# A change to a kernel

A Trainium2 kernel in raw Bass. Each change is traced through the code before it is run; then its result is given, and at the end why.

## The inputs

From the reference program:

~~~python
D_MODEL = 1024
BATCH = 1
SEQ = 256
DEPTH = 1
D_MIX = D_MODEL
D_POOL = D_MIX // 2
POOL_WINDOWS = (2, 4, 8, 16)
N_POOL_GROUPS = len(POOL_WINDOWS)
POOL_GROUP = D_POOL // N_POOL_GROUPS
D_ATTN = D_MIX - D_POOL
HEAD_DIM = 64
N_HEADS = D_ATTN // HEAD_DIM
DILATED_PATTERNS = ((128, 1), (512, 4), (2048, 16))
Q_BLOCK = 128
N_EXPERTS = 32
TOP_K = 4
D_EXPERT = D_MODEL
SWIGLU_LIMIT = 7.0
SWIGLU_ALPHA = 1.702
EPS = 1e-5
NEG_INF = -1e30
kernel_name = 'hybrid_pool_dilated_attn_moe'
_drawn_inputs = setup_inputs
def setup_inputs(seed: int = 0) -> dict:
    key = jax.random.key(seed)
    ks = jax.random.split(key, 14)
    f32 = jnp.float32
    d_in = D_POOL + 3 * D_ATTN
    nrm = lambda k, shape, scale: jax.random.normal(k, shape, f32) * scale
    return {
        'x': nrm(ks[0], (BATCH, SEQ, D_MODEL), 1.0),
        'g_mix': 1.0 + nrm(ks[1], (DEPTH, D_MODEL), 0.02),
        'w_in': nrm(ks[2], (DEPTH, D_MODEL, d_in), D_MODEL ** -0.5),
        'w_pool': nrm(ks[3], (DEPTH, N_POOL_GROUPS, POOL_GROUP, POOL_GROUP), POOL_GROUP ** -0.5),
        'pool_scale': 1.0 + nrm(ks[4], (DEPTH, D_POOL), 0.02),
        'w_out': nrm(ks[5], (DEPTH, D_MIX, D_MODEL), D_MIX ** -0.5),
        'g_ffn': 1.0 + nrm(ks[6], (DEPTH, D_MODEL), 0.02),
        'w_router': nrm(ks[7], (DEPTH, D_MODEL, N_EXPERTS), D_MODEL ** -0.5),
        'b_router': nrm(ks[8], (DEPTH, N_EXPERTS), 0.01),
        'w_gu': nrm(ks[9], (DEPTH, N_EXPERTS, D_MODEL, 2 * D_EXPERT), D_MODEL ** -0.5),
        'b_gu': nrm(ks[10], (DEPTH, N_EXPERTS, 2 * D_EXPERT), 0.01),
        'w_down': nrm(ks[11], (DEPTH, N_EXPERTS, D_EXPERT, D_MODEL), D_EXPERT ** -0.5),
        'b_down': nrm(ks[12], (DEPTH, N_EXPERTS, D_MODEL), 0.01),
        'g_final': 1.0 + nrm(ks[13], (D_MODEL,), 0.02),
    }
def setup_inputs(seed=0):
    import zlib
    import numpy as np
    out = dict(_drawn_inputs(seed))
    spreads = {}
    factors = {'b_gu': 8.0, 'b_down': 8.0, 'g_final': 2.745}
    for name, (base, spread) in spreads.items():
        noise = np.random.default_rng([zlib.crc32(name.encode()), seed]).standard_normal(out[name].shape)
        drawn = base * np.exp(spread * noise) if base else spread * noise
        out[name] = __import__('jax').numpy.asarray(drawn.astype(out[name].dtype))
    for name, factor in factors.items():
        out[name] = (out[name] * factor).astype(out[name].dtype)
    return out
~~~

## The kernel

This version passes the check below. Parts that the changes do not touch are left out, as marked.

~~~python
from contextlib import ExitStack
import concourse.bass as bass
import numpy as np
from concourse import mybir
F32 = mybir.dt.float32
F32R = mybir.dt.float32r
I32 = mybir.dt.int32
U32 = mybir.dt.uint32
ALU = mybir.AluOpType
ACT = mybir.ActivationFunctionType
AX = mybir.AxisListType
P = 128
T, D = 256, 1024
TT = T // P
DC = D // P
# ... lines 16 to 20 left out
E, K, FE = 32, 4, 1024
LIMIT, ALPHA, EPS = 7.0, 1.702, 1e-5
NEG = -1e30
SLOTS = 64
# ... lines 25 to 33 left out
PAIRS = E // 2
ROUND_TRIPLES = (6, 5, 5, 0)
MORE = sum(ROUND_TRIPLES)
_AT, _n = {}, 0
for _name, _w in (("ident", P), ("earlier", P), ("ones", P), ("slots", SLOTS), ("experts", E),
                  ("limits", 4), ("triples", 4), ("lncount0", P), ("lncount1", 2 * P), ("invcount", 4 * PAD),
                  ("fold", E)):
# ... lines 41 to 43 left out
def constants():
# ... lines 45 to 49 left out
    put("ident", np.eye(P))
    put("earlier", r[:, None] < r[None, :])
    put("ones", np.ones((P, P)))
    put("fold", np.tile(np.eye(E), (P // E, 1)))
    put("slots", np.tile(np.arange(SLOTS) + 1, (P, 1)))
    put("experts", np.tile(np.arange(E), (P, 1)))
    put("triples", np.tile(ROUND_TRIPLES, (P, 1)))
    put("limits", np.tile([SLOTS, 2 * SLOTS, 3 * SLOTS, T], (P, 1)))
    diff = np.arange(T)[:, None] - np.arange(T)[None, :]
# ... lines 59 to 64 left out
def hybrid_layer(nc, x, g_mix, w_in, w_pool, pool_scale, w_out, g_ffn, w_router, b_router,
                 w_gu, b_gu, w_down, b_down, g_final, consts, out):
    KB = 1024
    with ExitStack() as ctx:
# ... lines 69 to 73 left out
        def at(name, shape, dt, off):
            size = 4
            for s in shape[1:]:
                size *= s
            assert off + size <= arena_bytes, (name, off, size)
            return nc.alloc_sbuf_tensor_at(name, shape, dt, offset=base + off)
        W = PAD + T
# ... lines 81 to 84 left out
        xT = at("xT", [P, DC, 2, SLOTS], F32, 168 * KB)
        gu = at("gu", [P, FE], F32, 172 * KB)
# ... lines 87 to 97 left out
        disp = at("disp", [P, TT, 2, SLOTS], F32, 192 * KB + 256)
# ... lines 99 to 113 left out
        hTh = at("hTh", [P, DC, T], F32R, 168 * KB)
        hTl = at("hTl", [P, DC, T], F32R, 176 * KB)
# ... lines 116 to 119 left out
        mixh = [at("mixh0", [P, DC // 2, T], F32R, 168 * KB), at("mixh1", [P, DC // 2, T], F32R, 176 * KB)]
        mixl = [at("mixl0", [P, DC // 2, T], F32R, 172 * KB), at("mixl1", [P, DC // 2, T], F32R, 180 * KB)]
        pooled = at("pooled", [P, 4, T], F32, 64 * KB)
        wpool = at("wpool", [P, 4, P], F32, 68 * KB)
        wsA = at("wsA", [P, 4, W], F32, 70 * KB)
        wsB = at("wsB", [P, 3, W], F32, 70 * KB + 16 * W)
        sm1 = at("sm1", [P, H, 2 * P], F32, 77 * KB + 512)
        sm0 = at("sm0", [P, H, P], F32, 85 * KB + 512)
        uT = at("uT", [P, 4, W], F32, 184 * KB)
        qT = at("qT", [P, 4, T], F32, 188 * KB + 256)
# ... lines 130 to 136 stand in the diff
        weighted = at("weighted", [P, TT, K, E], F32, 183 * KB)
        top = [0]
        def small(name, shape, dt=F32):
            size = 4
            for s in shape[1:]:
                size *= s
            top[0] += (size + 31) // 32 * 32
            return at(name, shape, dt, top[0] - (size + 31) // 32 * 32)
        top[0] = 197 * KB + 4 * TT * H * (HD + 1)
        cst = small("cst", [P, N_CONST])
        wrt = small("wrt", [P, DC, E])
        rsb = small("rsb", [P, T])
        brt = small("brt", [P, E])
# ... lines 150 to 154 left out
        gT = small("gT", [P, DC])
# ... lines 156 to 160 left out
        top[0] = 197 * KB
        lg = small("lg", [P, TT, E])
# ... lines 163 to 169 left out
        mask = small("mask", [P, TT, E])
        comb = small("comb", [P, TT, E])
        ssqh = small("ssqh", [P, 2])
        rank = small("rank", [P, TT, E])
        most = small("most", [P, 1])
        over = small("over", [P, 4])
        nover = small("nover", [P, 1])
        further = small("further", [P, 1], I32)
        cpair = small("cpair", [P, TT, 2])
        rpair = small("rpair", [P, TT, 2])
        biasT = small("biasT", [P, 2 * DC, E])
        assert top[0] <= 197 * KB + 4 * TT * H * (HD + 1)
        ps = ctx.enter_context(nc.psum_tensor("ps", [P, 8, 512], F32))
        GU = (0, 2)
        Y = (4, 5)
        M = (6, 7)
        ATT = (6, 7, 4, 5)
        def c_(name, rows=P):
            lo, hi = _AT[name]
            return cst[0:rows, lo:hi]
        def bc(ap, *dims):
            return ap.broadcast_to(list(dims))
        x_loaded = [sem(f"x_loaded{b}") for b in range(DC // 2)]
        half_used = sem("half_used")
        halves_loaded = [sem(f"halves_loaded{r}") for r in range(2)]
        early_loaded, extra_loaded = sem("early_loaded"), sem("extra_loaded")
# ... lines 196 to 209 left out
        bgu_loaded, bdown_loaded = sem("bgu_loaded"), sem("bdown_loaded")
# ... lines 211 to 213 left out
        squares, inv_ready, rstd_ready, scaled = sem("squares"), sem("inv_ready"), sem("rstd_ready"), sem("scaled")
# ... lines 215 to 230 left out
        projected, h2_turned, h2T_act, h2T_dve, logits = (
            sem("projected"), sem("h2_turned"), sem("h2T_act"), sem("h2T_dve"), sem("logits"))
# ... lines 233 to 236 left out
        rounds_ready, combT_ready, comb2_zeroed = sem("rounds_ready"), sem("combT_ready"), sem("comb2_zeroed")
        bdown_zeroed = sem("bdown_zeroed")
        unit_used = sem("unit_used")
        biasT_ready, bias_added = sem("biasT_ready"), sem("bias_added")
# ... lines 241 to 243 left out
        first_disp, disp_ready, gated_ready, gathered, xT_ready = (
            sem("first_disp"), sem("disp_ready"), sem("gated_ready"), sem("gathered"), sem("xT_ready"))
# ... lines 246 to 263 left out
        def _(sp):
# ... lines 265 to 285 left out
            sp.dma_start(brt[:], b_router.broadcast_to([P, E])).then_inc(router_loaded, 16)
            sp.dma_start(gT[:].rearrange("p (k r) -> p k r", r=4),
# ... lines 288 to 293 left out
            def load_gu(e, u, s, half):
                dst = raw[:, s:s + 2].rearrange("p b r n -> p (b r n)")
                src = w_gu[0, bass.ds(e, 1), 4 * u * P:4 * (u + 1) * P, :].rearrange("a (p r) n -> p (a r n)", r=4)
                sp.dma_start(dst, src).then_inc(gu_loaded[half][u], 16)
            def load_gu_piece(e, k, s, loaded):
                src = w_gu[0, bass.ds(e, 1), 4 * (k // 2) * P:4 * (k // 2 + 1) * P, :].rearrange("a (p r) n -> p (a r) n", r=4)
                sp.dma_start(raw[:, s], src[:, 2 * (k % 2):2 * (k % 2) + 2, :]).then_inc(loaded[k], 16)
            def load_half(e, r, s):
                src = w_gu[0, bass.ds(e, 1), 0:4 * P, :].rearrange("a (p r) n -> p (a r) n", r=4)
                sp.dma_start(raw[:, s, r, :], src[:, r, :]).then_inc(halves_loaded[r], 16)
            def load_down(e, u, s, loaded):
                src = w_down[0, bass.ds(e, 1), :, :].rearrange("a (p r) n -> p (a r) n", r=8)
                sp.dma_start(raw[:, s].rearrange("p b (r n) -> p (b r) n", r=2),
                             src[:, 4 * u:4 * u + 4, :]).then_inc(loaded[u], 16)
            def load_pieces(e, u, s):
                src = w_down[0, bass.ds(e, 1), :, :].rearrange("a (p r) n -> p (a r) n", r=8)
                for v in range(2):
                    sp.dma_start(raw[:, s, v, :].rearrange("p (r n) -> p r n", r=2),
                                 src[:, 4 * u + 2 * v:4 * u + 2 * v + 2, :]).then_inc((halves_loaded, piece_loaded)[u][v], 16)
# ... lines 313 to 318 left out
                                   for u in range(2))
            sp.dma_start(raw[:, 1:3].rearrange("p b r n -> p (b r) n")[:, 1:4, :], low_rows[:, 1:4, :]).then_inc(
                gu_loaded[0][0], 16)
            sp.wait_ge(half_used, 2)
            load_down(0, 1, 0, down_loaded[0])
            sp.wait_ge(win_used, 1)
# ... lines 325 to 331 stand in the diff
            sp.dma_start(early[:, 0, :], low_rows[:, 0, :]).then_inc(early_loaded, 16)
            sp.dma_start(early[:, 1, :], high_rows[:, 2, :]).then_inc(early_loaded, 16)
            load_gu_piece(1, 3, 7, second_loaded)
            sp.wait_ge(half_projected, 2)
            load_down(0, 0, 8, down_loaded[0])
            sp.wait_ge(projected, 3)
            load_gu_piece(1, 2, 6, second_loaded)
# ... lines 339 to 346 stand in the diff
            def iteration(j, third, last=False, small=None, small_next=None):
                i = number(j, third)
                a = pair_of(i) * 2
                nxt = pair_of(i + 1) * 2
                def at_(k):
                    return buffer(j, third, k)
# ... lines 353 to 376 left out
                        free(i, k + u)
                        load_pieces(a + 1, u, at_(k + u))
                else:
                    for u in range(DN_U):
                        down(a + 1, u, k + u, down_loaded[1])
                if not last:
# ... lines 383 to 388 stand in the diff
            for third in range(3):
                iteration(0, third)
            with sp.Fori(1, triples) as j:
                for third in range(3):
                    iteration(j, third)
            iteration(triples, 0)
            iteration(triples, 1, small_next=last_loaded)
            iteration(triples, 2, last=True)
            sp.wait_ge(unit_used, number(triples, 2) * ITER_U + PRE_U)
# ... lines 398 to 400 left out
            for h in range(2):
                sp.wait_ge(out_ready[1 + h], 1)
                sp.dma_start(out[0, P:T, h * 512:(h + 1) * 512], outs[:, 1, h * 512:(h + 1) * 512]).then_inc(stored, 16)
            sp.wait_ge(stored, 16 * (TT + 1))
        @block.gpsimd
        def _(pool):
# ... lines 407 to 420 left out
            for g, w in enumerate(WINDOWS):
                ins = pool.tensor_tensor(pooled[:, g, 0:PAD], window_sums(g)[:, PAD:2 * PAD],
                                         c_("invcount")[:, g * PAD:(g + 1) * PAD], ALU.mult)
# ... lines 424 to 432 left out
        def _(act):
# ... lines 434 to 437 left out
            act.activation(scrap[:, 0:1], c_("ident")[:, 0:1], ACT.Sqrt)
# ... lines 439 to 441 left out
            def turned_high(b):
                act.wait_ge(x_turned, b + 1)
                for c in (2 * b, 2 * b + 1):
                    ins = act.activation(hTh[:, c, :], ps[:, b, (c % 2) * T:(c % 2 + 1) * T], ACT.Copy,
# ... lines 446 to 471 left out
            act.activation(scrap[:, 1:2], c_("ident")[:, 0:1], ACT.Exp)
# ... lines 473 to 503 left out
            for j in range(4):
                act.wait_ge(attended, j + 1)
                act.activation(mixh[1][:, j, :], ps[:, ATT[j], 0:T],
                               ACT.Copy).then_inc(ymix_ready, 1)
            act.wait_ge(ypool_done, 1)
            for g in range(4):
                ins = act.activation(mixh[0][:, g, :], ps[:, 4 + g // 2, (g % 2) * T:(g % 2 + 1) * T], ACT.Copy,
# ... lines 511 to 513 left out
            act.activation(scrap[:, 2:3], c_("ident")[:, 0:1], ACT.Sqrt)
            def root(t):
                act.wait_ge(inv_ready, t + 2)
                act.activation(rs[:, t:t + 1], inv[:, t:t + 1], ACT.Sqrt).then_inc(rstd_ready, 1)
                act.wait_ge(rstd_ready, t + 2)
            def scale_half(t, u):
                act.activation(h2[:, t, u * 512:(u + 1) * 512].rearrange("p (r q) -> p q r", r=4),
                               acc[:, t, u * 512:(u + 1) * 512].rearrange("p (q r) -> p q r", r=4), ACT.Copy,
                               scale=rs[:, t:t + 1]).then_inc(scaled, 1)
            def copy_turned(count, t, c, n, bank):
                act.wait_ge(h2_turned, count)
# ... lines 525 to 531 stand in the diff
            act.activation(junk2[1][:, 0:512], acc[:, 1, 0:512], ACT.Square, accum_out=ssqh[:, 0:1]).then_inc(squares, 1)
            root(0)
            scale_half(0, 0)
# ... lines 535 to 545 stand in the diff
            act.wait_ge(top_ready, 1)
            for t in range(TT):
                act.activation(e4[:, t, :], v8[:, t, 0:K], ACT.Exp, bias=nv1[:, t:t + 1],
                               accum_out=s4[:, t:t + 1]).then_inc(exp4_done, 1)
            act.activation(scrap[:, 4:5], c_("ident")[:, 0:1], ACT.Sigmoid)
            def gu_copy(e, half, used):
                act.wait_ge(unit_used, used)
# ... lines 553 to 566 left out
            act.wait_ge(rounds_ready, 1)
            last_pair = act.snap(act.value_load(further[0:1, 0:1], min_val=0, max_val=MORE) * 3 + (PAIRS - 1))
# ... lines 569 to 571 left out
            def iteration(i, last):
# ... lines 573 to 579 left out
                else:
                    act.activation(scrap[:, 5:6], c_("ones")[:, 0:1], ACT.Sqrt)
# ... lines 582 to 597 left out
        def _(dve):
# ... lines 599 to 610 left out
            def turned_low(b):
                dve.wait_ge(hTh_ready, b + 1)
                for c in (2 * b, 2 * b + 1):
                    ins = dve.scalar_tensor_tensor(
                        out=hTl[:, c, :], in0=ps[:, b, (c % 2) * T:(c % 2 + 1) * T], scalar=vecT[:, c:c + 1],
                        in1=hTh[:, c, :].bitcast(F32), op0=ALU.mult, op1=ALU.subtract)
# ... lines 617 to 631 left out
            link(dve.tensor_scalar(inv[:], ssq[:], 1.0 / D, EPS, ALU.mult, ALU.add))
# ... lines 633 to 636 left out
            dve.tensor_scalar(rsq[:], rs[:], HD ** -0.5, None, ALU.mult)
            for t in range(TT):
                ins = dve.tensor_scalar(diag[:, t, :], c_("ident"), rs[:, t:t + 1], None, ALU.mult)
            ins.then_inc(diag_ready, 1)
            for c in range(5):
                win_rest(1, c)
                if c == 2:
                    dve.wait_ge(rsb_turned, 1)
                    dve.tensor_copy(rsb[:], ps[:, 2, 0:T]).then_inc(rsb_ready, 1)
            def by_rstd(out_, bank):
                return dve.tensor_tensor(out_, ps[:, bank:bank + 2, :].rearrange("p a (b t) -> p (a b) t", b=2),
                                         bc(rsb[:].rearrange("p (a t) -> p a t", a=1), P, 4, T), ALU.mult)
# ... lines 649 to 657 left out
            def mask_and_max(n, sm, bank, lncount, keys):
                dve.wait_ge(scores, n + 1)
                dve.scalar_tensor_tensor(
                    out=sm[:], in0=ps[:, bank:bank + H * keys // 512, :].rearrange("p a (b k) -> p (a b) k", k=keys),
                    scalar=rsq[:, 1 - n:2 - n], in1=bc(c_(lncount).rearrange("p (a k) -> p a k", a=1), P, H, keys),
                    op0=ALU.mult, op1=ALU.add).then_inc(masked, 1)
                dve.wait_ge(masked, n + 1)
                link(dve.tensor_reduce(mxs[:, n, :], sm[:], AX.X, ALU.max))
                dve.tensor_scalar(nmx[:, n, :], mxs[:, n, :], -1.0, None, ALU.mult).then_inc(max_ready, 1)
            dve.wait_ge(const_loaded, 16)
            def normalise(tile, sm, keys):
                dve.wait_ge(exp_done, tile + 1)
                link(dve.reciprocal(rden[:, tile, :], den[:, tile, :]))
                dve.tensor_tensor(sm[:], sm[:], bc(rden[:, tile, :].rearrange("p (h a) -> p h a", a=1), P, H, keys),
                                  ALU.mult).then_inc(normalised, 1)
# ... lines 673 to 688 left out
            dve.tensor_scalar(vau[:, 0], ps[:, 2, :].rearrange("p (h d) -> p h d", h=H), rs[:, 0:1], None,
                              ALU.mult).then_inc(v_ready, 1)
            copy_probs(5)
            for j in range(4):
                dve.wait_ge(ymix_ready, j + 1)
                dve.tensor_tensor(mixl[1][:, j, :], ps[:, ATT[j], 0:T],
                                  mixh[1][:, j, :].bitcast(F32), ALU.subtract).then_inc(ymix_dve, 1)
            dve.wait_ge(windows_summed, 1)
            for g, w in enumerate(WINDOWS):
                ins = dve.scalar_tensor_tensor(out=pooled[:, g, PAD:T], in0=window_sums(g)[:, 2 * PAD:W], scalar=1.0 / w,
                                               in1=uT[:, g, 2 * PAD:W], op0=ALU.mult, op1=ALU.subtract)
# ... lines 700 to 702 left out
            for g in range(4):
                dve.wait_ge(ypool_high, g // 2 + 1)
                ins = dve.scalar_tensor_tensor(
                    out=mixl[0][:, g, :], in0=ps[:, 4 + g // 2, (g % 2) * T:(g % 2 + 1) * T],
                    scalar=vecT[:, DC + g:DC + g + 1],
                    in1=mixh[0][:, g, :].bitcast(F32), op0=ALU.mult, op1=ALU.subtract)
# ... lines 709 to 714 left out
            def copy_turned(count, t, c, n, bank):
                dve.wait_ge(h2_turned, count)
                dve.tensor_copy(h2T[:, c:c + n, t * P:(t + 1) * P],
                                ps[:, bank, 0:n * P].rearrange("p (c t) -> p c t", c=n)).then_inc(h2T_dve, 1)
            def inverse_tile(t, count):
                dve.wait_ge(squares, count + 1)
                link(dve.tensor_scalar(inv[:, t:t + 1], ssq[:, t:t + 1], 1.0 / D, EPS, ALU.mult, ALU.add))
                dve.reciprocal(inv[:, t:t + 1], inv[:, t:t + 1]).then_inc(inv_ready, 1)
            def top(t):
                dve.wait_ge(logits, t + 1)
                dve.wait_ge(rstd_ready, t + 2)
                link(dve.scalar_tensor_tensor(out=lg[:, t, :], in0=ps[:, t, 0:E], scalar=rs[:, t:t + 1],
                                              in1=brt[:], op0=ALU.mult, op1=ALU.add))
                link(dve.max(v8[:, t, :], lg[:, t, :]))
                link(dve.max_index(i8[:, t, :], v8[:, t, :], lg[:, t, :]))
                link(dve.tensor_tensor(onehot[:, t], bc(c_("experts").rearrange("p (a e) -> p a e", a=1), P, K, E),
                                       bc(i8[:, t, 0:K].rearrange("p (k a) -> p k a", a=1), P, K, E), ALU.is_equal))
                dve.tensor_reduce(mask[:, t, :], onehot[:, t].rearrange("p k e -> p e k"), AX.X,
                                  ALU.add).then_inc(mask_ready, 1)
            def first_slots(t, counts):
                dve.wait_ge(ranked, t + 1)
                dve.wait_ge(mask_ready, t + 1)
                link(dve.scalar_tensor_tensor(out=rank[:, t, :], in0=counts, scalar=1.0, in1=mask[:, t, :],
                                              op0=ALU.add, op1=ALU.mult))
                return dve.tensor_tensor(disp[:, t, :, :],
                                         bc(c_("slots").rearrange("p (a s) -> p a s", a=1), P, 2, SLOTS),
                                         bc(rank[:, t, 0:2].rearrange("p (a b) -> p a b", b=1), P, 2, SLOTS), ALU.is_equal)
            def gather_copy(job, count):
                dve.wait_ge(gathered, count)
                dve.tensor_tensor(xT[:, 4 * job:4 * job + 4].rearrange("p c e s -> p c (e s)"),
                                  ps[:, M[job], :].rearrange("p (c s) -> p c s", c=4),
                                  bc(gT[:, 4 * job:4 * job + 4].rearrange("p (c a) -> p c a", a=1), P, 4, P),
                                  ALU.mult).then_inc(xT_ready, 1)
            dve.wait_ge(router_loaded, 48)
# ... lines 749 to 759 stand in the diff
            inverse_tile(0, 2)
            dve.wait_ge(projected, 3)
            for q in range(2):
                cols = slice(512 + q * 256, 768 + q * 256)
                dve.tensor_tensor(acc[:, 1, cols], ps[:, 3, q * 256:(q + 1) * 256], acc[:, 1, cols], ALU.add).then_inc(
# ... lines 765 to 784 stand in the diff
                                          op0=ALU.is_lt, op1=ALU.mult))
            link(dve.tensor_reduce(nover[:], over[:], AX.X, ALU.add))
            dve.tensor_copy(further[:], nover[:]).then_inc(rounds_ready, 1)
            link(dve.tensor_tensor(weighted[:].rearrange("p t k e -> p (t k) e"),
                                   onehot[:].rearrange("p t k e -> p (t k) e"),
                                   bc(g4[:].rearrange("p t (k a) -> p (t k) a", a=1), P, TT * K, E), ALU.mult))
            link(dve.tensor_reduce(comb[:], weighted[:].rearrange("p t k e -> p t e k"), AX.X, ALU.add))
            dve.wait_ge(comb2_zeroed, 1)
            for h in range(2):
                ins = dve.tensor_copy(comb2[:, :, h * SLOTS:h * SLOTS + E], comb[:])
# ... lines 795 to 798 left out
            def build_gated(count):
                dve.wait_ge(pair_copied, count)
                for t in range(TT):
                    for a in range(2):
                        ins = dve.tensor_scalar(gated[:, t, a, :, :],
                                                bc(c_("slots").rearrange("p (a s) -> p a s", a=1), P, 2, SLOTS),
                                                rpair[:, t, a:a + 1], cpair[:, t, a:a + 1], ALU.is_equal, ALU.mult)
                ins.then_inc(gated_ready, 1)
            def build_disp(e):
                for t in range(TT):
                    mine = rank[:, t, bass.ds(e, 2)].rearrange("p (a b) -> p a b", b=1)
                    ins = dve.tensor_tensor(disp[:, t, :, :],
                                            bc(c_("slots").rearrange("p (a s) -> p a s", a=1), P, 2, SLOTS),
                                            bc(mine, P, 2, SLOTS), ALU.is_equal)
# ... lines 813 to 822 left out
            dve.wait_ge(rounds_ready, 1)
            last_pair = dve.snap(dve.value_load(further[0:1, 0:1], min_val=0, max_val=MORE) * 3 + (PAIRS - 1))
            dve.wait_ge(comb_turned, 1)
            dve.tensor_copy(combT[:], ps[:, 4, 0:T].rearrange("p (t q) -> p t q", t=TT)).then_inc(combT_ready, 1)
            turned = ps[:, M[0]:M[0] + 2, :].rearrange("p a (m s) -> p (a m) s", s=SLOTS)
            def clip(n, e):
                dve.wait_ge(gu_turned, n + 1)
                dve.tensor_tensor(biased[:].rearrange("p m x s -> p (m x) s"), turned,
                                  bc(biasT[:, :, bass.ds(e, 1)], P, 2 * DC, SLOTS), ALU.add).then_inc(bias_added, 1)
# ... lines 832 to 834 left out
            def swiglu(e, half):
                dve.wait_ge(sig_done, e + 1)
                dve.tensor_tensor(sig[:], gate[:], sig[:], ALU.mult).then_inc(gsig_done, 1)
                dve.wait_ge(gsig_done, e + 1)
                dve.scalar_tensor_tensor(out=actT[:, half], in0=lin[:], scalar=1.0, in1=sig[:], op0=ALU.add,
                                         op1=ALU.mult).then_inc(act_ready, 1)
            def add_scattered(i, job):
# ... lines 842 to 848 stand in the diff
                if not isinstance(i, int):
                    for job in range(4):
                        add_scattered(i, job)
                dve.wait_ge(disp_turned, i + 1)
                dve.tensor_copy(dispT[:].rearrange("p a t q -> p (a t q)"), ps[:, M[0], :]).then_inc(dispT_ready, 1)
                mine = 0 if isinstance(i, int) else dve.snap(pair_of(i) * 2)
                if not last:
                    dve.wait_ge(pair_taken, i + 1)
                    e = 2 if isinstance(i, int) else dve.snap(pair_of(i + 1) * 2)
                    build_disp(e)
# ... lines 859 to 866 stand in the diff
                    clip(i * 2 + 2, e)
            iteration(0, False)
            with dve.Fori(1, last_pair) as i:
                iteration(i, False)
            iteration(last_pair, True)
            dve.wait_ge(unit_used, (last_pair + 1) * ITER_U)
# ... lines 873 to 878 left out
            def weigh(t, h):
                cols = slice(h * 512, (h + 1) * 512)
                return dve.scalar_tensor_tensor(out=outs[:, t, cols], in0=acc[:, t, cols], scalar=rs[:, t:t + 1],
                                                in1=gfin[:, cols], op0=ALU.mult, op1=ALU.mult)
# ... lines 883 to 885 left out
            dve.tensor_tensor(outs[:, 0, 0:512], acc[:, 0, 0:512], gfin[:, 0:512], ALU.mult).then_inc(out_weighted, 1)
# ... lines 887 to 893 left out
        def _(pe):
            def mm(out_, lhsT, rhs, start=True, stop=True, shared=False):
                return pe.matmul(out_, lhsT, rhs, start=start, stop=stop, skip_group_check=shared)
            pe.wait_ge(ident_loaded, 16)
            def turn_x(b):
                pe.wait_ge(x_loaded[b], 16)
                for c in (2 * b, 2 * b + 1):
                    for t in range(TT):
                        ins = pe.transpose(ps[:, b, (c % 2) * T + t * P:(c % 2) * T + (t + 1) * P],
                                           acc[:, t, c * P:(c + 1) * P], c_("ident"))
                ins.then_inc(x_turned, 1)
            for _ in range(3):
                mm(ps[:, 4, 0:P], c_("ident"), c_("ident"))
            turn_x(0)
            pe.wait_ge(vec_loaded, 48)
            pe.transpose(ps[:, 7, 0:2 * DC + 4], vecs[:], c_("ident", 2 * DC + 4)[:, 0:2 * DC + 4]).then_inc(vec_turned, 1)
            def by_channel(c, bank, h, column):
                last = c == DC - 1
                for j in range(4):
                    o = ps[:, bank + j // 2, (j % 2) * T:(j % 2 + 1) * T]
                    cols = slice(column + j * P, column + (j + 1) * P)
                    first = c == 0
                    mm(o, winh[h][c][:, cols], hTh[:, c, :], start=first and j % 2 == 0, stop=False, shared=True)
                    mm(o, winh[h][c][:, cols], hTl[:, c, :], start=False, stop=False, shared=True)
                    ins = mm(o, winl[h][c][:, cols], hTh[:, c, :], start=False, stop=last, shared=True)
                return ins
            def first_chunk(parts):
                for product, (w, x_) in enumerate(((winh, hTh), (winh, hTl), (winl, hTh))):
                    if product == 1:
                        pe.wait_ge(hTl_ready, 1)
                    for n, (bank, column) in enumerate(parts):
                        if product != 1:
                            pe.wait_ge((win_low if product else win_high)[0], n + 1)
                        for j in range(4):
                            mm(ps[:, bank + j // 2, (j % 2) * T:(j % 2 + 1) * T],
                               w[0][0][:, column + j * P:column + (j + 1) * P], x_[:, 0, :],
                               start=product == 0 and j % 2 == 0, stop=False, shared=True)
            def by_token(c, h, column):
                first, last = c == 0, c == DC - 1
                for t in range(TT):
                    o, cols, tok = ps[:, 2 + t, :], slice(column, column + DA), slice(t * P, (t + 1) * P)
                    mm(o, hTh[:, c, tok], winh[h][c][:, cols], start=first, stop=False)
                    mm(o, hTh[:, c, tok], winl[h][c][:, cols], start=False, stop=False)
                    ins = mm(o, hTl[:, c, tok], winh[h][c][:, cols], start=False, stop=last)
                return ins
            for _ in range(5):
                mm(ps[:, 5, 0:P], c_("ident"), c_("ident"))
# ... lines 941 to 944 left out
            for c in range(1, DC):
# ... lines 946 to 951 left out
                if c == 6:
                    pe.wait_ge(const_loaded, 16)
                    pe.wait_ge(diag_ready, 1)
                    for t in range(TT):
                        ins = mm(ps[:, 2, t * P:(t + 1) * P], c_("ones"), diag[:, t, :])
# ... lines 957 to 959 left out
            def score(n, bank, keys):
                tile = 1 - n
                for h in range(H):
# ... lines 963 to 965 left out
                    ins = mm(ps[:, bank + s // per, (s % per) * keys:(s % per + 1) * keys],
# ... lines 967 to 981 left out
            def project(t, n, chunks):
                tok, cols, o = slice(t * P, (t + 1) * P), slice(n * 512, (n + 1) * 512), ps[:, 2 * t + n, :]
                for c in chunks:
                    high, low = mixh[c // 4][:, c % 4, tok], mixl[c // 4][:, c % 4, tok]
                    mm(o, high, wouth[c][:, cols], start=c == 4, stop=False)
                    mm(o, high, woutl[c][:, cols], start=False, stop=False)
                    ins = mm(o, low, wouth[c][:, cols], start=False, stop=c == 3)
                return ins
            def turn_probs(n):
                for j in range(4):
                    src = sm0[:, 4 * (n - 4) + j, :] if n >= 4 else sm1[:, 2 * n + j // 2, (j % 2) * P:(j % 2 + 1) * P]
                    ins = pe.transpose(ps[:, 4 + n % 4, j * P:(j + 1) * P], src, c_("ident"))
# ... lines 994 to 1015 left out
            def attend(j, kb):
                for a in range(2):
                    rows, s = slice(a * HD, (a + 1) * HD), 4 * a + j
                    ins = mm(ps[rows, ATT[j], kb * P:T], vau[:, kb, 2 * j + a, :],
                             prT[s // 4][:, s % 4, 2 * kb:2 + kb, :].rearrange("p b q -> p (b q)"),
                             start=kb == 1, stop=kb == 0, shared=True)
# ... lines 1022 to 1035 left out
            for c in range(4, DC):
                pe.wait_ge(ymix_dve, c - 3)
                if c == 6:
# ... lines 1039 to 1042 left out
                    for g in range(4):
                        ins = mm(ps[:, 4 + g // 2, (g % 2) * T:(g % 2 + 1) * T], wpool[:, g, :], pooled[:, g, :])
# ... lines 1045 to 1060 left out
            def turn_chunks(t, chunks, bank):
                for n, c in enumerate(chunks):
                    ins = pe.transpose(ps[:, bank, n * P:(n + 1) * P], acc[:, t, c * P:(c + 1) * P], c_("ident"))
                return ins
            def route(t, chunks):
                for c in chunks:
                    ins = mm(ps[c % 4 * E:(c % 4 + 1) * E, 1 + t, 0:P], wrt[:, c, :], h2T[:, c, t * P:(t + 1) * P],
                             start=c < 4, stop=c >= 4, shared=True)
                return ins
            def fold(t):
                pe.wait_ge(parts_ready, t + 1)
                mm(ps[:, t, 0:E], parts[:, :], c_("fold")).then_inc(logits, 1)
            def first_gather(t, chunks):
                for c in chunks:
                    ins = mm(ps[:, M[c // 4], (c % 4) * P:(c % 4 + 1) * P],
                             h2[:, t, c * P:(c + 1) * P],
                             disp[:, t, :, :], start=t == 0 and c % 4 == 0, stop=t == TT - 1, shared=True)
                return ins
            pe.wait_ge(added, 1)
            turn_chunks(0, range(4), 4).then_inc(h2_turned, 1)
            turn_chunks(0, range(4, DC), 5).then_inc(h2_turned, 1)
            project(1, 1, range(2, 4)).then_inc(projected, 1)
            pe.wait_ge(wrt_scaled, 1)
            pe.wait_ge(h2T_act, 1)
            pe.wait_ge(h2T_dve, 1)
# ... lines 1086 to 1107 stand in the diff
            pe.wait_ge(scaled, 2)
            first_gather(0, range(4, 6))
            pe.wait_ge(mask_ready, 2)
            mm(ps[:, 3, 0:E], c_("earlier"), mask[:, 1, :], start=False, shared=True).then_inc(ranked, 1)
            first_gather(0, range(6, DC))
            mm(ps[:, 5, 0:E], c_("ones"), mask[:, 0, :], stop=False)
# ... lines 1114 to 1122 stand in the diff
                        ins = mm(ps[:, M[job], (c % 4) * P:(c % 4 + 1) * P],
                                 h2[:, t, c * P:(c + 1) * P],
                                 disp[:, t, :, :], start=t == 0, stop=t == TT - 1)
                ins.then_inc(gathered, 1)
            def gu_unit(half, c, s, count, pieces=None, place=None):
                r = c % 2
                if pieces is third_loaded and c < 2:
# ... lines 1130 to 1135 left out
                for b in range(2):
                    for h in range(2):
                        col = h * FE + b * 512
                        weights = (raw[:, s, r, :] if place is None else place)[:, col:col + 512]
                        ins = mm(ps[h * SLOTS:(h + 1) * SLOTS, GU[half] + b, :], xT[:, c, half, :],
# ... lines 1141 to 1144 left out
            def down_unit(half, u, s, count, last=False):
                if not last:
                    pe.wait_ge(down_loaded[half][u], count * 16)
                for r in range(4):
# ... lines 1149 to 1151 left out
                    for h in range(2):
                        col = r % 2 * D + h * 512
                        ins = mm(ps[h * SLOTS:(h + 1) * SLOTS, Y[half], :], actT[:, half, m, :],
                                 raw[:, s, r // 2, col:col + 512], start=m == 0, stop=m == DC - 1)
                ins.then_inc(unit_used, 1)
            def turn_gu(e):
                pe.wait_ge(gu_copied, e + 1)
                for m in range(DC):
                    ins = pe.transpose(ps[:, M[m // 4], (m % 4) * P:(m % 4 + 1) * P],
                                       gu[:, m * P:(m + 1) * P], c_("ident"))
                ins.then_inc(gu_turned, 1)
            def scatter(t, biases):
                for h in range(2):
                    rows = slice(h * SLOTS, (h + 1) * SLOTS)
                    if biases:
                        mm(ps[:, M[h], :], combT[rows, t, :], bdown[rows, :], stop=False)
                    for a in range(2):
                        ins = mm(ps[:, M[h], :], dispT[rows, a, t, :], ysc[rows, a, :],
# ... lines 1170 to 1176 stand in the diff
                    pe.wait_ge(extra_loaded, 16)
                gu_unit(0, c, 1 + c // 2, 1, place=early[:, 0, :] if c == 0 else early[:, 1, :] if c == 6
                        else extra[:, :] if c == DC - 1 else None)
            for c in range(2):
                gu_unit(1, c, buffer(None, 0, 0), 0, second_loaded)
            pe.wait_ge(comb_ready, 1)
            for t in range(TT):
                ins = pe.transpose(ps[:, 4, t * P:(t + 1) * P], comb2[:, t, :], c_("ident"))
# ... lines 1185 to 1191 stand in the diff
                for k in range(DC):
                    if not (first and k < 2):
                        gu_unit(1, k, buffer(j, third, k // 2), i - 1, pieces)
                    if k == (2 if first else 1):
                        pe.wait_ge(gate_clipped, i * 2 + 1)
                        pe.wait_ge(up_clipped, i * 2 + 1)
                    if k == 1 and not first:
# ... lines 1199 to 1206 left out
                    if k == 3:
# ... lines 1208 to 1210 left out
                        for a in range(2):
                            for t in range(TT):
                                ins = pe.transpose(ps[:, M[0], (2 * a + t) * P:(2 * a + t + 1) * P],
                                                   gated[:, t, a, :, :].rearrange("p c s -> p (c s)"), c_("ident"))
                        ins.then_inc(disp_turned, 1)
                pe.wait_ge(act_ready, i * 2 + 1)
                down_unit(0, 0, buffer(j, third, 4), i + 1)
                if not last:
                    pe.wait_ge(disp_ready, i + 2)
                    pe.wait_ge(dispT_ready, i + 1)
                    gather(0)
                    if not first:
# ... lines 1223 to 1229 stand in the diff
                    pe.wait_ge(added, i * 4 - 4 + (TT + 4))
                    turn_gu(i * 2 + 1)
                    down_unit(0, 1, buffer(j, third, 5), i + 1)
                gap = GU_U if last else 0
                if not last:
                    for k in range(DC):
                        gu_unit(0, k, buffer(j, third, 6 + k // 2), i + 1, third_loaded if first else None)
# ... lines 1237 to 1249 left out
            def last_scatter(a, t):
                for h in range(2):
                    rows = slice(h * SLOTS, (h + 1) * SLOTS)
                    ins = mm(ps[:, 2 * t + h, :], dispT[rows, a, t, :], ysc[rows, a, :], start=a == 0, stop=a == 1)
# ... lines 1254 to 1259 left out
            with pe.Fori(1, triples) as j:
                for third in range(3):
                    iteration(j, third, False)
            iteration(triples, 0, False, biases=True)
            iteration(triples, 1, False)
            iteration(triples, 2, True, pieces=last_loaded)
            pe.wait_ge(outputs_ready, triples * 6 + 9)
            last_scatter(1, 0)
            last_scatter(1, 1)
_INS = ["x", "g_mix", "w_in", "w_pool", "pool_scale", "w_out", "g_ffn", "w_router", "b_router",
        "w_gu", "b_gu", "w_down", "b_down", "g_final"]
def kernel(**inputs):
# ... lines 1272 to 1279 left out
    args.append(nc.dram_tensor("out", (1, T, D), F32, kind="ExternalOutput").ap())
# ... lines 1281 to 1283 left out
~~~

## The check

Each version is built for the chip and then run in the instruction-level simulator with its race detector on. The run must end, and the outputs must be finite and agree with the reference within bounds. A version can fail by a data race, a semaphore race, a deadlock, NaN or inf, wrong values, a read of memory that it has not written, or a refusal by the build. The simulator fills memory that was never written with NaN and refuses most reads of bytes that still belong to an earlier tile.

## Change 1, to the kernel above

~~~diff
--- before.py
+++ after.py
@@ -130,7 +130,7 @@
         kT = at("kT", [P, 4, T], F32, 192 * KB + 256)
         vau = at("vau", [P, TT, H, HD], F32, 197 * KB)
         prT = [at("prT0", [P, H // 2, 3, P], F32, 188 * KB + 256), at("prT1", [P, H // 2, 3, P], F32, 89 * KB + 512)]
-        bgu = at("bgu", [E, 2 * FE], F32, 188 * KB + 256)
+        bgu = at("bgu", [P, 2, FE // 4], F32, 188 * KB + 256)
         junk2 = [at(f"junk2{t}", [P, D], F32, (192 * KB + 256, 188 * KB)[t]) for t in range(TT)]
         h2T = at("h2T", [P, DC, T], F32, 176 * KB)
         onehot = at("onehot", [P, TT, K, E], F32, 195 * KB + 256)
@@ -325,7 +325,9 @@
             sp.dma_start(raw[:, 3], high_rows[:, 0:2, :]).then_inc(gu_loaded[0][1], 16)
             sp.wait_ge(attended, 4)
             load_gu_piece(1, 1, 5, second_loaded)
-            sp.dma_start(bgu[:], b_gu[0]).then_inc(bgu_loaded, 16)
+            for g in range(4):
+                src = b_gu[0].rearrange("e (h g n) -> g e h n", h=2, g=4)
+                sp.dma_start(bgu[32 * g:32 * (g + 1)], src[g]).then_inc(bgu_loaded, 16)
             sp.wait_ge(ypool_done, 1)
             load_gu_piece(1, 0, 4, second_loaded)
             sp.wait_ge(half_projected, 1)
@@ -339,8 +341,6 @@
             sp.wait_ge(logits, 2)
             sp.dma_start(extra[:], high_rows[:, 3, :]).then_inc(extra_loaded, 16)
             load_half(2, 0, buffer(None, 0, GU_U + DN_U))
-            sp.wait_ge(rounds_ready, 1)
-            triples = sp.snap(sp.value_load(further[0:1, 0:1], min_val=0, max_val=MORE) + 4)
             def free(i, k):
                 before = PRE_U + k - RAW
                 sp.wait_ge(unit_used, i * ITER_U + (before if isinstance(i, int) and i == 0 and before < 4 else before + 1))
@@ -383,6 +383,8 @@
                     gate_up(nxt + 1, ITER_U, 1, small_next)
                     down(nxt, 0, ITER_U + GU_U, down_loaded[0])
             iteration(None, 0, small=third_loaded, small_next=fourth_loaded)
+            sp.wait_ge(rounds_ready, 1)
+            triples = sp.snap(sp.value_load(further[0:1, 0:1], min_val=0, max_val=MORE) + 4)
             sp.wait_ge(bdown_zeroed, 1)
             for h in range(2):
                 sp.dma_start(bdown[h * SLOTS:h * SLOTS + E, :], b_down[0, :, h * 512:(h + 1) * 512]).then_inc(bdown_loaded, 16)
@@ -525,7 +527,7 @@
                 act.activation(h2T[:, c:c + n, t * P:(t + 1) * P], ps[:, bank, 0:n * P].rearrange("p (c t) -> p c t", c=n),
                                ACT.Copy).then_inc(h2T_act, 1)
             act.wait_ge(added, 1)
-            act.wait_ge(biasT_ready, 4)
+            act.wait_ge(biasT_ready, 1)
             act.activation(junk2[0][:], acc[:, 0, :], ACT.Square, accum_out=ssq[:, 0:1]).then_inc(squares, 1)
             copy_turned(1, 0, 0, 4, 4)
             act.wait_ge(half_added, 1)
@@ -535,11 +537,12 @@
             act.wait_ge(added, 2)
             act.activation(junk2[1][:, 512:D], acc[:, 1, 512:D], ACT.Square, accum_out=ssqh[:, 1:2]).then_inc(squares, 1)
             copy_turned(3, 1, 0, 4, 6)
+            copy_turned(4, 1, 4, 4, 7)
             act.wait_ge(routed, 2)
             act.wait_ge(logits, 1)
             act.activation(parts[:], ps[:, 2, 0:P], ACT.Copy).then_inc(parts_ready, 1)
+            root(1)
             scale_half(0, 1)
-            root(1)
             scale_half(1, 0)
             scale_half(1, 1)
             act.activation(scrap[:, 3:4], c_("ones")[:, 0:1], ACT.Exp)
@@ -749,11 +752,9 @@
             for c in range(DC):
                 ins = dve.tensor_scalar(wrt[:, c, :], wrt[:, c, :], vecT[:, DC + 4 + c:DC + 5 + c], None, ALU.mult)
             ins.then_inc(wrt_scaled, 1)
-            dve.wait_ge(bgu_loaded, 16)
-            for g in range(4):
-                src = bgu[:].rearrange("e (h g q r) -> e g r h q", h=2, g=4, r=8)
-                ins = dve.transpose(biasT[32 * g:32 * (g + 1)].rearrange("p (r h) e -> p r h e", h=2), src[:, g])
-                ins.then_inc(biasT_ready, 1)
+            dve.wait_ge(bgu_loaded, 64)
+            dve.transpose(biasT[:].rearrange("p (r h) e -> p r h e", h=2),
+                          bgu[:].rearrange("p h (q r) -> p r h q", r=8)).then_inc(biasT_ready, 1)
             add_mixer(0, 0, 2, 1).then_inc(added, 1)
             add_mixer(1, 0, 1, 2).then_inc(half_added, 1)
             copy_turned(2, 0, 4, 4, 5)
@@ -765,20 +766,24 @@
                     added if q else half_added, 1)
             dve.wait_ge(routed, 1)
             dve.tensor_copy(parts[:], ps[:, 1, 0:P]).then_inc(parts_ready, 1)
-            copy_turned(4, 1, 4, 4, 7)
+            top(0)
             dve.wait_ge(squares, 5)
             link(dve.tensor_tensor(ssq[:, 1:2], ssqh[:, 0:1], ssqh[:, 1:2], ALU.add))
             inverse_tile(1, 4)
-            top(0)
             first_slots(0, ps[:, 5, 0:E]).then_inc(first_disp, 1)
             top(1)
             dve.tensor_scalar(nv1[:], v8[:, :, 0], -1.0, None, ALU.mult).then_inc(top_ready, 1)
             first_slots(1, ps[:, 3, 0:E]).then_inc(disp_ready, 1)
+            for n in range(2):
+                dve.wait_ge(gathered, n + 1)
+                dve.tensor_tensor(xT[:, 2 * n:2 * n + 2].rearrange("p c e s -> p c (e s)"),
+                                  ps[:, M[0], n * T:(n + 1) * T].rearrange("p (c s) -> p c s", c=2),
+                                  bc(gT[:, 2 * n:2 * n + 2].rearrange("p (c a) -> p c a", a=1), P, 2, P),
+                                  ALU.mult).then_inc(xT_ready, 1)
+            gather_copy(1, 3)
             dve.wait_ge(exp4_done, 2)
             link(dve.reciprocal(r4[:], s4[:]))
             link(dve.tensor_tensor(g4[:], e4[:], bc(r4[:].rearrange("p (t a) -> p t a", a=1), P, TT, K), ALU.mult))
-            gather_copy(0, 1)
-            gather_copy(1, 2)
             dve.wait_ge(ranked, 3)
             link(dve.tensor_reduce(most[:], ps[:, 5, 0:E], AX.X, ALU.max))
             link(dve.scalar_tensor_tensor(out=over[:], in0=c_("limits"), scalar=most[:, 0:1], in1=c_("triples"),
@@ -842,7 +847,7 @@
                 dve.wait_ge(scattered, i * 4 - 4 + (job + 1))
                 part = acc[:, job // 2, (job % 2) * 512:(job % 2 + 1) * 512]
                 dve.tensor_tensor(part, ps[:, M[job % 2], :], part, ALU.add).then_inc(added, 1)
-            dve.wait_ge(biasT_ready, 4)
+            dve.wait_ge(biasT_ready, 1)
             clip(0, 0)
             def iteration(i, last):
                 swiglu(i * 2, 0)
@@ -859,8 +864,8 @@
                     pair_ranks(e)
                     build_gated(i + 2)
                     next_round(e, i + 2)
-                    gather_copy(0, i * 2 + 3)
-                    gather_copy(1, i * 2 + 4)
+                    gather_copy(0, i * 2 + 4)
+                    gather_copy(1, i * 2 + 5)
                 clip(i * 2 + 1, mine + 1)
                 swiglu(i * 2 + 1, 1)
                 if not last:
@@ -1086,22 +1091,18 @@
             route(0, range(DC)).then_inc(routed, 1)
             pe.wait_ge(half_added, 1)
             turn_chunks(1, range(4), 6).then_inc(h2_turned, 1)
+            fold(0)
             pe.wait_ge(added, 2)
             turn_chunks(1, range(4, DC), 7).then_inc(h2_turned, 1)
-            fold(0)
-            for _ in range(4):
-                mm(ps[:, 3, P:2 * P], c_("ident"), c_("ident"))
-            pe.wait_ge(h2T_act, 2)
-            pe.wait_ge(h2T_dve, 2)
+            for _ in range(3):
+                mm(ps[:, 4, 0:P], c_("ident"), c_("ident"))
+            pe.wait_ge(h2T_act, 3)
             route(1, range(DC)).then_inc(routed, 1)
-            for _ in range(4):
-                mm(ps[:, 3, P:2 * P], c_("ident"), c_("ident"))
-            fold(1)
-            for _ in range(4):
-                mm(ps[:, 3, P:2 * P], c_("ident"), c_("ident"))
             pe.wait_ge(mask_ready, 1)
             mm(ps[:, 5, 0:E], c_("earlier"), mask[:, 0, :]).then_inc(ranked, 1)
             mm(ps[:, 3, 0:E], c_("ones"), mask[:, 0, :], stop=False, shared=True)
+            fold(1)
+            mm(ps[:, 4, 0:P], c_("ident"), c_("ident"))
             pe.wait_ge(first_disp, 1)
             pe.wait_ge(scaled, 1)
             first_gather(0, range(4))
@@ -1114,9 +1115,8 @@
             mm(ps[:, 5, 0:E], c_("ones"), mask[:, 1, :], start=False).then_inc(ranked, 1)
             pe.wait_ge(disp_ready, 1)
             pe.wait_ge(scaled, 3)
-            first_gather(1, range(4)).then_inc(gathered, 1)
-            pe.wait_ge(scaled, 4)
-            first_gather(1, range(4, DC)).then_inc(gathered, 1)
+            first_gather(1, range(2)).then_inc(gathered, 1)
+            first_gather(1, range(2, 4)).then_inc(gathered, 1)
             def gather(job):
                 for c in range(4 * job, 4 * job + 4):
                     for t in range(TT):
@@ -1170,7 +1170,10 @@
                                  start=a == 0 and not biases, stop=a == 1)
                     ins.then_inc(scattered, 1)
             for c in range(DC):
-                pe.wait_ge(xT_ready, c // 4 + 1)
+                if c == 2:
+                    pe.wait_ge(scaled, 4)
+                    first_gather(1, range(4, DC)).then_inc(gathered, 1)
+                pe.wait_ge(xT_ready, min(c // 2, 2) + 1)
                 if c == 0:
                     pe.wait_ge(early_loaded, 32)
                 if c == DC - 1:
@@ -1185,7 +1188,7 @@
             ins.then_inc(comb_turned, 1)
             pe.wait_ge(rounds_ready, 1)
             turn_gu(0)
-            pe.wait_ge(biasT_ready, 4)
+            pe.wait_ge(biasT_ready, 1)
             triples = pe.snap(pe.value_load(further[0:1, 0:1], min_val=0, max_val=MORE) + 4)
             def iteration(j, third, last, first=False, biases=False, pieces=None):
                 i = number(j, third)
@@ -1223,7 +1226,7 @@
                         pe.wait_ge(added, i * 4 - 4 + (TT + 4))
                     gather(1)
                     down_unit(0, 1, buffer(j, third, 5), i + 1)
-                    pe.wait_ge(xT_ready, i * 2 + 4)
+                    pe.wait_ge(xT_ready, i * 2 + 5)
                     turn_gu(i * 2 + 1)
                 else:
                     pe.wait_ge(dispT_ready, i + 1)
~~~

### Trace

1. Inventory, in diff order.
- `bgu` goes from `[E, 2*FE]` to `[P, 2, 256]` at 188 KB + 256.
- SP issues four bias DMAs on `bgu_loaded` (64 in total).
- SP's `rounds_ready` wait and its `triples` load move behind `iteration(None, 0)`.
- ACT waits `biasT_ready` 1, takes `copy_turned(4,1,4,4,7)`, and runs `root(1)` before `scale_half(0,1)`.
- DVE uses one transpose into `biasT`, runs `top(0)` earlier, and copies xT in three parts: two halves of bank 6, then bank 7. Those copies now precede the exp4 work.
- Steady `gather_copy` counts become i*2+4 and i*2+5.
- PE moves `fold(0)` and `fold(1)`, and its filler matmuls go to bank 4. It splits the bank 6 gather into two `gathered` increments and moves the bank 7 gather to c == 2. The `xT_ready` and `biasT_ready` waits change.

2. Bias layout. 2048 = h 2 × g 4 × n 256, so `src[g]` is [32, 2, 256] and matches `bgu[32*g:32*(g+1)]`. Partition 32g+e holds n = 8q+r. The transpose input `p r h q` is [128, 8, 2, 32] and the output `p r h e` is the same shape. The Trainium skill's VectorE page says the DVE transposes 32×32 blocks independently, so partition 32g+q receives column q of its own group, which is the old result. The waits ask for 64 = 4×16, a full total.

3. Bytes of `bgu`: 188.25 to 190.25 KB, now on all partitions. `prT[0]` and `qT` begin there. SP issues the load after `attended` 4, when the attention matmuls that read them are over. `uT` ends at 188.25 KB if W = 272, the value its neighbour `qT` suggests. `junk2[1]` (188 to 192 KB) is written by ACT behind `act.wait_ge(biasT_ready, 1)`, and the single transpose increments exactly once. No clash.

4. Could SP overwrite anything, or hang, with `rounds_ready` later? `free(0, k)` still guards the slots. With `buffer` starting at slot 4 and nine slots, k=6 gives before = 1, slot 1, last read by c=1 in the first unit. k=7 and k=8 follow units 2 and 3. k=16 has before 11, so it waits for 12, which PE reaches in its own first iteration. PE's `rounds_ready` comes from DVE, which needs no DMA issued behind SP's moved wait. `bdown` is used only with `biases=True`, in a later iteration. Lines 353 to 376 are left out; nothing printed makes the first iteration need `triples`.

5. The turned copies. `h2T_act` is incremented by copies 1, 3 and 4, total 3; `h2T_dve` by copy 2, total 1. PE waits `h2T_act` 1 and `h2T_dve` 1 before route(0), then `h2T_act` 3 before route(1). All eight chunks of both tiles are covered. The bank 4 fillers come after ACT's read of bank 4, by the earlier `h2T_act` 1.

6. Is there a cycle around `fold(0)`? It waits `parts_ready` 1. DVE makes that after `projected` 3 and `routed` 1, both already issued by PE. DVE's second `added` needs no later PE work. PE then turns into bank 7, ACT copies, and route(1) runs. ACT writes `parts` after `routed` 2 and `logits` 1. `top(0)` needs `logits` 1 and `rstd_ready` 2, from `root(0)`. `mask_ready` 1 therefore arrives, and `fold(1)` overwrites bank 1 only after DVE's parts copy. The chain has no loop.

7. `top(0)` now writes `onehot` before `squares` 5. `onehot` spans 195.25 to 196.25 KB and overlaps the end of `junk2[0]` (192.25 to 196.25). The square that writes `junk2[0]` is the third one, and `inverse_tile(0, 2)` has waited for 3. `junk2[1]` ends at 192 KB. Ordered.

8. Rank banks. PE writes bank 5, DVE's `first_slots(0)` reads it, and PE rewrites bank 5 only after `first_disp` 1. Bank 3 starts with the ones product after `added` 2, then accumulates mask 1 with start=False. `fold(1)` in between targets bank 1, so the bits of bank 3 stand.

9. The split gather. `M[0]` is bank 6. PE issues:
`first_gather(1, range(2)).then_inc(gathered, 1)`
`first_gather(1, range(2, 4)).then_inc(gathered, 1)`
Chunks 0 and 1 write columns 0 to 255 of bank 6; chunks 2 and 3 write columns 256 to 511 of the same bank. No wait stands between the two lines.
DVE does `dve.wait_ge(gathered, n + 1)` and, for n = 0, reads `ps[:, M[0], 0:256]` over all 128 partitions.
So `gathered` = 1 releases DVE just as PE runs the matmuls for c = 2 and c = 3 into bank 6. Does any semaphore keep them apart? DVE's read waits only for 1, and PE's next wait is for `scaled` 4 or `xT_ready`, after both gathers have been issued.
The bytes are disjoint, but the skill's PSUM page says that a TensorE write and a VectorE read of one bank × quadrant collide even at disjoint columns, with an error and wrong read data. Here every quadrant is shared. The page's rule is to guard by bank, not by address.

10. Can timing rescue it? DVE is usually already waiting: its preceding work ends with `disp_ready`, which PE itself waits for. Two fp32 chunks with 128 moving columns follow the increment directly, so overlap is likely, and nothing orders the accesses in any case. Before the change, a copy of bank 6 waited for all four of its chunks while PE went on in bank 7.

11. Remaining counts. The initial increments of `gathered` are 3: two halves and bank 7 at c == 2. For i = 0 the steady copies wait 4 and 5, and the last value of `xT_ready` is 5, matching `i * 2 + 5`. For i = 1 they are 6, 7 and 7. For the first gate, c = 0,1 wait 1; c = 2,3 wait 2; c = 4..7 wait 3. DVE waits `gathered` 3 after it has delivered `xT_ready` 1 and 2, so PE can pass c = 0 and 1 and reach the bank 7 gather. No hang.

12. Bank 5's `most` read is now later than `gather_copy(1, 3)`. PE writes bank 5 again only as Y in its iteration, past `pe.wait_ge(rounds_ready, 1)`. GU banks 0 and 1 begin after `disp_ready`, which follows `top(1)`. Both closed.

13. Weighing. Bias layout, counts and the moved SP wait hold. The one fault is in bank 6: DVE's first half copy against PE's gather of chunks 2 and 3, unordered. The forecast is a PSUM bank conflict there. The residual chance of passing rests on a detector that compares bytes only.

Verdict before the run: it fails with a data race (chance of passing: 14 in 100).

### Result

The version failed with a data race.

~~~text
PsumBankConflict: PSUM bank conflict (core 0): DVE READ(ps) and the earlier PE WRITE(ps) both use PSUM bank 6, partitions 0-31, and nothing orders them: the earlier instruction is PE instruction #574 and engine DVE is only synchronized with PE instructions through #572.
Prior Instruction I-2259 :  PE Matmult out=[dt.float32@ps_set+3456:[[4096, 128], [1, 128]]] in=[dt.float32@disp_66_set+128:[[256, 128], [1, 128]], dt.float32@h2_65_set+1408:[[2048, 128], [1, 128]]] start_tensor_calc=False stop_tensor_calc=True tile_size=(128, 128) tile_position=(0, 0)  update:S[gathered]++1
Current Instruction I-1310 : DVE TensorTensor wait:S[gathered]>=1 out=[dt.float32@xT_53_set:[[1024, 128], [1, 256]]] in=[dt.float32@ps_set+3072:[[4096, 128], [1, 256]], dt.float32@gT_178_set:[[8, 128], [1, 2], [0, 128]]] op=AluOpType.mult  update:S[xT_ready]++1
~~~

## Trying a fix

Steps 9 and 10 found this fault. DVE's read of bank 6 at offset 3072 with wait:S[gathered]>=1 knows PE only through #572, while PE #574 writes ps_set+3456, chunk 3 of that bank. The first half copy must wait for both gathered increments.

~~~diff
--- before.py
+++ after.py
@@ -775,6 +775,6 @@
             dve.tensor_scalar(nv1[:], v8[:, :, 0], -1.0, None, ALU.mult).then_inc(top_ready, 1)
             first_slots(1, ps[:, 3, 0:E]).then_inc(disp_ready, 1)
+            dve.wait_ge(gathered, 2)
             for n in range(2):
-                dve.wait_ge(gathered, n + 1)
                 dve.tensor_tensor(xT[:, 2 * n:2 * n + 2].rearrange("p c e s -> p c (e s)"),
                                   ps[:, M[0], n * T:(n + 1) * T].rearrange("p (c s) -> p c s", c=2),
~~~

At gathered 2 every bank 6 matmul has completed, and PE writes that bank next in turn_gu(0), behind rounds_ready. Both increments come before PE waits for xT_ready, so the wait cannot hang. Totals stay at 3 for gathered and xT_ready, and the bank 7 gather still follows xT_ready 1. The remaining risk is a second fault the first one hid, perhaps around the moved SP wait or bank 7. Chance of passing: 84 in 100.

The patched version passed the check.

The run confirms that a wait for `gathered` 2 orders both half copies behind the whole bank 6 gather; the patched version was not run on a chip. It cures the fault. The first copy's overlap with the gather of chunks 2 and 3 is given up, while `xT_ready` still comes in parts. "must wait for both `gathered` increments" is too strong: the chunks could also be gathered in different banks.

## Why change 1 failed

The deciding rule is from the Trainium skill's PSUM page: a TensorE write and a VectorE read of one bank × quadrant at once collide even at disjoint columns. A chip is harmed where they overlap: an error and wrong read data (not run).

Before the change the first increment came after `first_gather(1, range(4))`, so bank 6 was complete before DVE read it.

The trace in hindsight. The forecast was right. Step 9 decided it: it judged by bank, not by byte. Step 3 took W = 272 from the address of `qT`. Step 4 rested on left-out values: `PRE_U`, `RAW` and the body of `buffer`, besides the lines it admitted. The result settles the doubt of step 13, "a detector that compares bytes only": the checker compares banks and partitions. The failing run does not test the counts of step 11. The patched version keeps those counts and the moved SP wait, which supports steps 4 and 11.

To carry over. When a PSUM gather is split so that a reader can start on its first part, check that the parts still being written by TensorE lie in another bank, or another quadrant, than the part being read. Disjoint columns do not separate them.
